# Ordering of expert row gathers, row scatter-adds and the first expert weight loads in the MoE phase

A Trainium2 kernel in raw Bass, reviewed for correctness before it was run.

## The reference

~~~python
import math
import jax
import jax.numpy as jnp
from jax import lax
import numpy as np
D_MODEL = 1024
BATCH = 1
SEQ = 1024
DEPTH = 1
DN_HEAD_DIM = 64
DN_WIDTH = D_MODEL // 4
DN_HEADS = DN_WIDTH // DN_HEAD_DIM
DN_CONV = 4
DN_CHUNK = 64
AT_HEAD_DIM = 64
AT_WIDTH = D_MODEL // 2
AT_HEADS = AT_WIDTH // AT_HEAD_DIM
WINDOWS = ((128, 1), (512, 4), (2048, 16))
AT_BLOCK = 128
N_BUCKETS = 32
MAX_DISTANCE = 2048
CV_WIDTH = D_MODEL // 4
CV_KERNEL = 31
MIX_WIDTH = DN_WIDTH + AT_WIDTH + CV_WIDTH
N_IN = 4 * DN_WIDTH + 2 * DN_HEADS + 3 * AT_WIDTH + 2 * CV_WIDTH
N_GROUPS = 4
EXPERTS_PER_GROUP = 8
N_EXPERTS = N_GROUPS * EXPERTS_PER_GROUP
TOP_K = 2
D_EXPERT = D_MODEL // 2
MOE_BLOCK = 128
NEG_INF = -1e30
EPS = 1e-6
kernel_name = 'hymba_style_deltanet_dilated_conformer_hmoe'
def _rms_norm(x, g):
    xf = x.astype(jnp.float32)
    return (xf * lax.rsqrt(jnp.mean(xf * xf, axis=-1, keepdims=True) + EPS) * g).astype(x.dtype)
def _layer_norm(x, g, b):
    xf = x.astype(jnp.float32)
    mu = jnp.mean(xf, axis=-1, keepdims=True)
    var = jnp.mean(jnp.square(xf - mu), axis=-1, keepdims=True)
    return ((xf - mu) * lax.rsqrt(var + EPS) * g + b).astype(x.dtype)
def _l2norm(x):
    return x * lax.rsqrt(jnp.sum(x * x, axis=-1, keepdims=True) + EPS)
def _causal_depthwise_conv(x, w):
    width, ch = w.shape
    return lax.conv_general_dilated(x, w[:, None, :], window_strides=(1,), padding=[(width - 1, 0)],
                                    dimension_numbers=('NWC', 'WIO', 'NWC'), feature_group_count=ch)
def _chunked_gated_delta_rule(q, k, v, g, beta):
    bsz, heads, seq, dk = q.shape
    dv = v.shape[-1]
    n = seq // DN_CHUNK
    q, k, v = (t.reshape(bsz, heads, n, DN_CHUNK, t.shape[-1]) for t in (q, k, v))
    g, beta = (t.reshape(bsz, heads, n, DN_CHUNK) for t in (g, beta))
    G = jnp.cumsum(g, axis=-1)
    idx = jnp.arange(DN_CHUNK)
    causal = idx[:, None] >= idx[None, :]
    strict = idx[:, None] > idx[None, :]
    decay = jnp.exp(jnp.where(causal, G[..., :, None] - G[..., None, :], -jnp.inf))
    kb = k * beta[..., None]
    a_mat = jnp.where(strict, jnp.einsum('bhnid,bhnjd->bhnij', kb, k) * decay, 0.0)
    eye = jnp.eye(DN_CHUNK, dtype=a_mat.dtype)
    t_mat = lax.linalg.triangular_solve(a_mat + eye, jnp.broadcast_to(eye, a_mat.shape),
                                        left_side=True, lower=True, unit_diagonal=True)
    e_g = jnp.exp(G)[..., None]
    w_mat = t_mat @ (kb * e_g)
    u_mat = t_mat @ (v * beta[..., None])
    qk = jnp.einsum('bhnid,bhnjd->bhnij', q, k) * decay
    q_dec = q * e_g
    k_dec = k * jnp.exp(G[..., -1:] - G)[..., None]
    g_last = jnp.exp(G[..., -1])[..., None, None]
    def step(state, xs):
        w_c, u_c, qk_c, qd_c, kd_c, gl_c = xs
        v_new = u_c - w_c @ state
        o_c = qd_c @ state + qk_c @ v_new
        state = state * gl_c + jnp.swapaxes(kd_c, -1, -2) @ v_new
        return state, o_c
    xs = tuple(jnp.moveaxis(t, 2, 0) for t in (w_mat, u_mat, qk, q_dec, k_dec, g_last))
    state0 = jnp.zeros((bsz, heads, dk, dv), q.dtype)
    _, o = lax.scan(step, state0, xs)
    return jnp.moveaxis(o, 0, 2).reshape(bsz, heads, seq, dv)
def _gated_deltanet(q, k, v, z, a, b, conv_w, a_log, dt_bias, out_norm):
    out_dtype = q.dtype
    bsz, seq, _ = q.shape
    qkv = jax.nn.silu(_causal_depthwise_conv(jnp.concatenate([q, k, v], axis=-1), conv_w))
    q, k, v = jnp.split(qkv, 3, axis=-1)
    def heads(t):
        return t.reshape(bsz, seq, DN_HEADS, DN_HEAD_DIM).transpose(0, 2, 1, 3).astype(jnp.float32)
    q, k, v = heads(q), heads(k), heads(v)
    q = _l2norm(q) * (DN_HEAD_DIM ** -0.5)
    k = _l2norm(k)
    beta = jnp.swapaxes(jax.nn.sigmoid(b.astype(jnp.float32)), 1, 2)
    g = -jnp.exp(a_log.astype(jnp.float32)) * jax.nn.softplus(a.astype(jnp.float32) + dt_bias.astype(jnp.float32))
    g = jnp.swapaxes(g, 1, 2)
    o = jnp.swapaxes(_chunked_gated_delta_rule(q, k, v, g, beta), 1, 2)
    zf = z.reshape(bsz, seq, DN_HEADS, DN_HEAD_DIM).astype(jnp.float32)
    o = _rms_norm(o, out_norm.astype(jnp.float32)) * jax.nn.silu(zf)
    return o.reshape(bsz, seq, DN_WIDTH).astype(out_dtype)
def _t5_bucket(dist):
    max_exact = N_BUCKETS // 2
    d = jnp.maximum(dist, 1).astype(jnp.float32)
    log_bucket = max_exact + (jnp.log(d / max_exact) / math.log(MAX_DISTANCE / max_exact)
                              * (N_BUCKETS - max_exact)).astype(jnp.int32)
    return jnp.where(dist < max_exact, dist, jnp.minimum(log_bucket, N_BUCKETS - 1))
def _dilated_band_attention(q, k, v, rel_bias, window, dilation):
    bsz, seq, heads, hd = q.shape
    n_back = window // dilation
    length = seq // dilation
    padded = -(-length // AT_BLOCK) * AT_BLOCK
    nb = padded // AT_BLOCK
    bs = bsz * dilation
    def strided(t):
        t = t.reshape(bsz, length, dilation, heads, hd).transpose(0, 2, 1, 3, 4)
        return t.reshape(bs, length, heads, hd)
    qs = jnp.pad(strided(q), ((0, 0), (0, padded - length), (0, 0), (0, 0))).reshape(bs, nb, AT_BLOCK, heads, hd)
    def band(t):
        t = jnp.pad(strided(t), ((0, 0), (AT_BLOCK, padded - length), (0, 0), (0, 0)))
        t = t.reshape(bs, nb + 1, AT_BLOCK, heads, hd)
        return jnp.concatenate([t[:, :-1], t[:, 1:]], axis=2)
    kb, vb = band(k), band(v)
    rel = jnp.arange(AT_BLOCK)[:, None] + AT_BLOCK - jnp.arange(2 * AT_BLOCK)[None, :]
    key_idx = (jnp.arange(nb)[:, None] - 1) * AT_BLOCK + jnp.arange(2 * AT_BLOCK)[None, :]
    valid = ((rel >= 0) & (rel <= n_back))[None] & (key_idx >= 0)[:, None, :]
    bias = rel_bias[_t5_bucket(dilation * jnp.clip(rel, 0, n_back))]
    scores = jnp.einsum('bnqhd,bnkhd->bnhqk', qs, kb) + jnp.transpose(bias, (2, 0, 1))
    scores = jnp.where(valid[None, :, None], scores, NEG_INF)
    m = jnp.max(scores, axis=-1, keepdims=True)
    p = jnp.exp(scores - m)
    s = jnp.sum(p, axis=-1)
    o = jnp.einsum('bnhqk,bnkhd->bnqhd', p, vb) / jnp.swapaxes(s, 2, 3)[..., None]
    lse = jnp.swapaxes(m[..., 0] + jnp.log(s), 2, 3)
    def unstrided(t):
        t = t.reshape(bsz, dilation, padded, *t.shape[3:])[:, :, :length]
        t = jnp.swapaxes(t, 1, 2)
        return t.reshape(bsz, seq, *t.shape[3:])
    return unstrided(o), unstrided(lse)
def _dilated_attention(q, k, v, q_norm, k_norm, rel_bias):
    out_dtype = q.dtype
    bsz, seq, _ = q.shape
    def heads(t):
        return t.reshape(bsz, seq, AT_HEADS, AT_HEAD_DIM)
    q = _rms_norm(heads(q), q_norm).astype(jnp.float32) * (AT_HEAD_DIM ** -0.5)
    k = _rms_norm(heads(k), k_norm).astype(jnp.float32)
    v = heads(v).astype(jnp.float32)
    table = rel_bias.astype(jnp.float32)
    outs, lses = [], []
    for window, dilation in WINDOWS:
        o_g, lse_g = _dilated_band_attention(q, k, v, table, window, dilation)
        outs.append(o_g)
        lses.append(lse_g)
    weights = jax.nn.softmax(jnp.stack(lses), axis=0)
    o = jnp.einsum('gbsh,gbshd->bshd', weights, jnp.stack(outs))
    return o.reshape(bsz, seq, AT_WIDTH).astype(out_dtype)
def _conformer_conv(u, dw, dw_b, ln_g, ln_b):
    a, gate = jnp.split(u, 2, axis=-1)
    y = a * jax.nn.sigmoid(gate)
    y = _causal_depthwise_conv(y, dw) + dw_b
    y = _layer_norm(y, ln_g, ln_b)
    return jax.nn.silu(y)
def _hierarchical_moe(h, rg_w, rg_b, re_w, re_b, w_gate, w_up, w_down):
    bsz, seq, d = h.shape
    xt = h.reshape(-1, d)
    n_tok = xt.shape[0]
    g_logits = (xt @ rg_w).astype(jnp.float32) + rg_b.astype(jnp.float32)
    g_sel = jnp.argmax(g_logits, axis=-1)
    p_group = jnp.take_along_axis(jax.nn.softmax(g_logits, axis=-1), g_sel[:, None], axis=-1)
    e_logits = ((xt @ re_w).astype(jnp.float32) + re_b.astype(jnp.float32)).reshape(n_tok, N_GROUPS, EXPERTS_PER_GROUP)
    e_logits = jnp.take_along_axis(e_logits, g_sel[:, None, None], axis=1)[:, 0]
    top_v, top_i = lax.top_k(e_logits, TOP_K)
    gate = p_group * jax.nn.softmax(top_v, axis=-1)
    expert_id = g_sel[:, None] * EXPERTS_PER_GROUP + top_i
    n_assign = n_tok * TOP_K
    flat_e = expert_id.reshape(-1)
    order = jnp.argsort(flat_e)
    sorted_e = flat_e[order]
    tok = order // TOP_K
    counts = jnp.bincount(flat_e, length=N_EXPERTS)
    padded = (counts + MOE_BLOCK - 1) // MOE_BLOCK * MOE_BLOCK
    pad_end = jnp.cumsum(padded)
    pad_start = pad_end - padded
    start = jnp.cumsum(counts) - counts
    dest = pad_start[sorted_e] + jnp.arange(n_assign) - start[sorted_e]
    n_blocks = n_assign // MOE_BLOCK + N_EXPERTS
    buf = jnp.zeros((n_blocks * MOE_BLOCK, d), xt.dtype).at[dest].set(xt[tok])
    block_expert = jnp.minimum(jnp.searchsorted(pad_end, jnp.arange(n_blocks) * MOE_BLOCK, side='right'), N_EXPERTS - 1)
    def expert_block(args):
        xb, e = args
        hb = jax.nn.silu(xb @ w_gate[e]) * (xb @ w_up[e])
        return hb @ w_down[e]
    yb = lax.map(expert_block, (buf.reshape(n_blocks, MOE_BLOCK, d), block_expert))
    y_sorted = yb.reshape(-1, d)[dest] * gate.reshape(-1)[order][:, None].astype(xt.dtype)
    out = jnp.zeros((n_tok, d), xt.dtype).at[tok].add(y_sorted)
    return out.reshape(bsz, seq, d)
def setup_inputs(seed: int = 0) -> dict:
    key = jax.random.key(seed)
    ks = jax.random.split(key, 24)
    L = DEPTH
    def nrm(k, shape, scale):
        return jax.random.normal(k, shape, jnp.float32) * scale
    dt = jnp.exp(jax.random.uniform(ks[5], (L, DN_HEADS), minval=math.log(1e-3), maxval=math.log(1e-1)))
    return {
        'x': nrm(ks[0], (BATCH, SEQ, D_MODEL), 1.0),
        'norm_mix': 1.0 + nrm(ks[1], (L, D_MODEL), 0.02),
        'w_in': nrm(ks[2], (L, D_MODEL, N_IN), D_MODEL ** -0.5),
        'dn_conv': nrm(ks[3], (L, DN_CONV, 3 * DN_WIDTH), DN_CONV ** -0.5),
        'dn_a_log': jnp.log(jax.random.uniform(ks[4], (L, DN_HEADS), minval=1.0, maxval=16.0)),
        'dn_dt_bias': dt + jnp.log(-jnp.expm1(-dt)),
        'dn_out_norm': 1.0 + nrm(ks[6], (L, DN_HEAD_DIM), 0.02),
        'at_q_norm': 1.0 + nrm(ks[7], (L, AT_HEAD_DIM), 0.02),
        'at_k_norm': 1.0 + nrm(ks[8], (L, AT_HEAD_DIM), 0.02),
        'rel_bias': nrm(ks[9], (N_BUCKETS, AT_HEADS), 0.5),
        'cv_dw': nrm(ks[10], (L, CV_KERNEL, CV_WIDTH), CV_KERNEL ** -0.5),
        'cv_dw_bias': nrm(ks[11], (L, CV_WIDTH), 0.02),
        'cv_ln_g': 1.0 + nrm(ks[12], (L, CV_WIDTH), 0.02),
        'cv_ln_b': nrm(ks[13], (L, CV_WIDTH), 0.02),
        'w_out': nrm(ks[14], (L, MIX_WIDTH, D_MODEL), MIX_WIDTH ** -0.5),
        'norm_ffn': 1.0 + nrm(ks[15], (L, D_MODEL), 0.02),
        'router_group_w': nrm(ks[16], (L, D_MODEL, N_GROUPS), D_MODEL ** -0.5),
        'router_group_b': nrm(ks[17], (L, N_GROUPS), 0.01),
        'router_expert_w': nrm(ks[18], (L, D_MODEL, N_EXPERTS), D_MODEL ** -0.5),
        'router_expert_b': nrm(ks[19], (L, N_EXPERTS), 0.01),
        'ex_gate': nrm(ks[20], (L, N_EXPERTS, D_MODEL, D_EXPERT), D_MODEL ** -0.5),
        'ex_up': nrm(ks[21], (L, N_EXPERTS, D_MODEL, D_EXPERT), D_MODEL ** -0.5),
        'ex_down': nrm(ks[22], (L, N_EXPERTS, D_EXPERT, D_MODEL), D_EXPERT ** -0.5),
    }
def reference(x, norm_mix, w_in, dn_conv, dn_a_log, dn_dt_bias, dn_out_norm, at_q_norm, at_k_norm,
              rel_bias, cv_dw, cv_dw_bias, cv_ln_g, cv_ln_b, w_out, norm_ffn, router_group_w,
              router_group_b, router_expert_w, router_expert_b, ex_gate, ex_up, ex_down):
    splits = [DN_WIDTH] * 4 + [DN_HEADS] * 2 + [AT_WIDTH] * 3 + [2 * CV_WIDTH]
    offsets = [int(o) for o in np.cumsum(splits)[:-1]]
    for layer in range(DEPTH):
        h = _rms_norm(x, norm_mix[layer])
        proj = h @ w_in[layer]
        dq, dk, dv, dz, da, db, aq, ak, av, cu = jnp.split(proj, offsets, axis=-1)
        y_dn = _gated_deltanet(dq, dk, dv, dz, da, db, dn_conv[layer], dn_a_log[layer],
                               dn_dt_bias[layer], dn_out_norm[layer])
        y_at = _dilated_attention(aq, ak, av, at_q_norm[layer], at_k_norm[layer], rel_bias)
        y_cv = _conformer_conv(cu, cv_dw[layer], cv_dw_bias[layer], cv_ln_g[layer], cv_ln_b[layer])
        mixed = jnp.concatenate([y_dn, y_at, y_cv], axis=-1).astype(x.dtype)
        x = x + mixed @ w_out[layer]
        h = _rms_norm(x, norm_ffn[layer])
        x = x + _hierarchical_moe(h, router_group_w[layer], router_group_b[layer], router_expert_w[layer],
                                  router_expert_b[layer], ex_gate[layer], ex_up[layer], ex_down[layer])
    return x
_drawn_inputs = setup_inputs
def setup_inputs(seed=0):
    import zlib
    import numpy as np
    out = dict(_drawn_inputs(seed))
    spreads = {}
    factors = {'dn_out_norm': 12.251,
     'at_q_norm': 8.0,
     'at_k_norm': 6.009,
     'cv_ln_g': 11.572,
     'cv_ln_b': 4.465,
     'router_group_b': 17.519,
     'router_expert_b': 12.344,
     'norm_ffn': 3.178}
    for name, (base, spread) in spreads.items():
        noise = np.random.default_rng([zlib.crc32(name.encode()), seed]).standard_normal(out[name].shape)
        drawn = base * np.exp(spread * noise) if base else spread * noise
        out[name] = jnp.asarray(drawn.astype(out[name].dtype))
    for name, factor in factors.items():
        out[name] = (out[name] * factor).astype(out[name].dtype)
    return out
~~~

## The kernel before

This version passed the check below.

Parts that the change does not touch are left out, as marked.

~~~python
import math
from contextlib import ExitStack
import numpy as np
import concourse.bass as bass
from concourse import mybir
F32 = mybir.dt.float32
U32 = mybir.dt.uint32
ALU = mybir.AluOpType
ACT = mybir.ActivationFunctionType
AX = mybir.AxisListType
P = 128
SEQ = 1024
D = 1024
TILES = SEQ // P
KC = D // P
EPS = 1e-6
NEG = -1e30
DN_HEADS, HD = 4, 64
DN_W = DN_HEADS * HD
DN_TAPS = 4
AT_HEADS = 8
AT_W = AT_HEADS * HD
CV_W = 256
CV_TAPS = 31
N_IN = 4 * DN_W + 2 * DN_HEADS + 3 * AT_W + 2 * CV_W
WINDOWS = ((128, 1), (512, 4), (2048, 16))
N_BUCKETS, MAX_DISTANCE = 32, 2048
GROUPS, PER_GROUP = 4, 8
EXPERTS = GROUPS * PER_GROUP
DE = D // 2
FC = DE // P
NREL = SEQ + P
LEVELS = 7
C_ID, C_TRI, C_ONE, C_NEG, C_LVL = 0, P, 2 * P, 3 * P, 4 * P
C_BD = C_LVL + LEVELS * P
C_IOTA = C_BD + P
C_E = C_IOTA + P
C_J = C_E + EXPERTS
C_TOK = C_J + 8
C_HALF = C_TOK + TILES
C_J128 = C_HALF + 8
C_THR = C_J128 + 8
C_EJ = C_THR + 8
NCONST = C_EJ + 256
HALF = P // 2
PASSES = ([("whole", 0, 0), ("whole", 1, 1), ("second", 0, 1), ("halves", 16, 17),
# ... lines 47 to 50 left out
NP = len(PASSES)
EXTRA = 18
SLOTS = NP + EXTRA
RANKED = EXPERTS + 4
# ... lines 55 to 57 left out
COLUMN = [pass_column(n) for n in range(NP)]
def weight_loads():
    order = []
    for _, left, right in PASSES:
        order += [s for s in (left, right) if s not in order]
    order = list(dict.fromkeys(order))
    last = [max(n for n, pas in enumerate(PASSES) if s in pas[1:]) for s in order]
    issues = []
    for n, s in enumerate(order):
        freed = last[n - 3] if n >= 3 else None
        for m, part in enumerate(("gate", "up", "down")):
            after = n - 10 if freed is None else freed + (0.3, 0.6, 2.0)[m]
            issues.append((after, n, m, part, s, freed))
    return order, sorted(issues)
LOAD_ORDER, WEIGHT_ISSUES = weight_loads()
LOADED_AS = {s: n for n, s in enumerate(LOAD_ORDER)}
M_KEY, M_SAME, M_EYE, M_PLACE = 0, EXPERTS, 2 * EXPERTS, 3 * EXPERTS
NMOE = M_PLACE + RANKED
P_CVW = 0
P_DNW = P_CVW + 2 * CV_TAPS
P_GMIX = P_DNW + 6 * DN_TAPS
P_CVB = P_GMIX + KC
P_LNG = P_CVB + 2
P_LNB = P_LNG + 2
P_QN = P_LNB + 2
P_KN = P_QN + 1
P_ALOG = P_KN + 1
P_DT = P_ALOG + DN_HEADS
P_ON = P_DT + DN_HEADS
P_RB = P_ON + HD
P_RBIAS = P_RB + 36
NPARAM = P_RBIAS + GROUPS + EXPERTS
def shape_constants():
# ... lines 91 to 103 left out
    cols.append(np.broadcast_to(np.tile(np.arange(EXPERTS), 8), (P, 256)))
    return np.ascontiguousarray(np.concatenate([np.asarray(c, np.float32) for c in cols], 1))
def order_constants():
    part, e = np.arange(P)[:, None], np.arange(EXPERTS)[None, :]
    mine = part % EXPERTS
    column = np.arange(RANKED)[None, :]
    second = column >= EXPERTS
    sorted_as = column - EXPERTS * second
    takes = (sorted_as % 2 == mine // (EXPERTS // 2)) & (second == (part // EXPERTS % 2 == 1))
    cols = [np.broadcast_to(EXPERTS - 1.0 - e, (P, EXPERTS)), (e // (EXPERTS // 2) == mine // (EXPERTS // 2)),
            (e == mine), np.where(takes, sorted_as // 2, -1)]
# ... lines 115 to 137 left out
STEPS = projection_steps()
FIRST_QK = 28
FIRST_V = FIRST_QK + 2 * TILES
O_CU = N_IN - 2 * CV_W
WGROUPS = [(O_CU, 512), (0, 512), (512, 520), (1032, 512), (1544, 512), (2056, 512)]
GW = 520
DN_PIECES = (["split", "ss", "qkn", "norm", "gram", "inv1"]
             + [f"{s}{lv}" for lv in range(1, LEVELS) for s in ("x", "y")]
             + ["carry", "fresh", "emit", "osum", "onorm", "out"])
DN_LAG = len(DN_PIECES) // 2
# ... lines 148 to 186 left out
def build(nc, a, out, debug_stop=None):
    ctx = ExitStack()
    with ctx:
        def sem(name):
            return ctx.enter_context(nc.semaphore(name))
        arena = ctx.enter_context(nc.sbuf_tensor("arena", [P, 53200], F32))
        ps = ctx.enter_context(nc.psum_tensor("ps", [P, 8, 512], F32))
        def cut(at, *dims):
            size = int(np.prod(dims))
            flat = arena[:, at:at + size]
            if len(dims) == 1:
# ... lines 198 to 201 left out
        A, B, C, DV, E, F, G, H, I, J = 0, 8192, 16512, 24704, 28800, 34964, 41108, 43220, 45328, 47376
# ... lines 203 to 216 left out
        K = J + NCONST + NPARAM
# ... lines 218 to 237 left out
        AM = cut(E + 3072, 2, 4, P)
        T = cut(E + 4096, 4, P)
# ... lines 240 to 246 left out
        R = cut(K + 1792, DN_W)
# ... lines 248 to 288 left out
        r1 = A + 6144
        zero256 = cut(r1, 256)
        otmp = cut(r1 + 256, 256)
        slots = cut(r1 + 512, SLOTS)
# ... lines 293 to 300 left out
        tok_b = cut(r1 + 856, 2).bitcast(U32)
        dst_t = cut(r1 + 862, 2)
        row_b = cut(r1 + 858, 2).bitcast(U32)
        gate_b = cut(r1 + 1006, 2).bitcast(U32)
# ... lines 305 to 319 left out
        assert moe_at + 964 <= B
        tok_t = cut(r1 + 1000, 2)
        WSIZE = KC * DE
        w_gate = [cut(at, KC, DE) for at in (E, C, B + WSIZE)]
# ... lines 324 to 331 left out
        gates_dram = nc.dram_tensor("gate_by_choice", [2 * SEQ, 1], F32).ap()
        h2_dram = nc.dram_tensor("h2_rows", [SEQ, D], F32).ap()
# ... lines 334 to 349 left out
        Z = small[:, 16:32].rearrange("p (u h) -> p u h", u=2)
# ... lines 351 to 365 left out
        bias_dram = nc.dram_tensor("bias_by_distance", [AT_HEADS, NREL], F32).ap()
# ... lines 367 to 448 left out
        experts_known = sem("experts_known")
        weights_in = {part: [sem(f"{part}_in{n}") for n in range(3)] for part in ("gate", "up", "down")}
        extra_in = [sem(f"extra_in{n}") for n in range(2)]
        extra_down_in = [sem(f"extra_down_in{n}") for n in range(2)]
        rows_in = [sem(f"rows_in{n}") for n in range(2)]
        idx_copied = sem("idx_copied")
        rows_turned = sem("rows_turned")
# ... lines 456 to 470 left out
        def at_least(eng, s, value):
            if not isinstance(value, int) or value > 0:
                eng.wait_ge(s, value)
        def buffer_of(s):
            return LOADED_AS[s] % 3
        def weights_landed(s):
            return 16 * (LOADED_AS[s] // 3 + 1)
        def extras_loop(eng, body):
            more = eng.value_load(n_ov[0:1, 0:1], min_val=0, max_val=EXTRA)
            with eng.Fori(0, EXTRA // 2) as pair:
                for u in range(2):
                    with eng.If(more > 2 * pair + u):
                        body(2 * pair + u + NP, u, pair)
        def act_taken(step):
            glu = [n for n, s in enumerate(STEPS[:step + 1]) if s[1] == "glu"]
            return (dve_took, len(glu)) if STEPS[step][1] == "glu" else (act_took, step + 1 - len(glu))
        group_end = {g: max(n for n, s in enumerate(STEPS) if s[0] == g) + 1 for g in range(6)}
        pe_marks = {p: [p] for p in DN_PIECES if p not in ("ss", "qkn", "osum", "onorm")}
        pe_marks["split"] = ["split", "gb"]
        for lv in range(1, LEVELS - 1):
            pe_marks[f"y{lv}"] = [f"T{lv}", f"y{lv}"]
        act_marks = {"split": ["split", "decay"], "norm": ["norm"], "fresh": ["fresh"], "out": ["out"],
                     **{f"x{lv}": [f"x{lv}"] for lv in range(1, LEVELS)}}
        dve_marks = {**{p: [p] for p in ("ss", "qkn", "inv1", "carry", "emit", "osum", "onorm")}, "gram": ["gram", "am0", "qkD"],
                     **{f"y{lv}": ([f"T{lv}"] if lv < LEVELS - 1 else []) + [f"y{lv}"] for lv in range(1, LEVELS)}}
        pool_marks = {"split": ["tg", "sq"], "ss": ["rs"], "qkn": ["kb", "kdvb"], "gram": ["am1"],
                      **{f"x{lv}": [f"am{lv + 1}"] for lv in range(1, LEVELS - 1)}, "emit": ["osq"], "osum": ["ors"]}
        SCHEDULE = mixer_schedule()
        def in_order(marks):
            return [(ev[1], m) for ev in SCHEDULE if ev[0] == "dn" for m in marks.get(DN_PIECES[ev[2]], [])]
        PE_ORDER, ACT_ORDER, DVE_ORDER, POOL_ORDER = (in_order(m) for m in (pe_marks, act_marks, dve_marks, pool_marks))
        def pe_at(i, mark):
            return PE_ORDER.index((i, mark)) + 1
        def act_at(i, mark):
            return ACT_ORDER.index((i, mark)) + 1
        def dve_at(i, mark):
            return DVE_ORDER.index((i, mark)) + 1
        def pool_at(i, mark):
            return POOL_ORDER.index((i, mark)) + 1
        TURNS = []
        for ev in SCHEDULE:
            if ev[0] == "turn":
                TURNS += [("p", ev[1], g, c) for g, c in turn_groups(ev[1])]
            elif ev[0] == "att_out":
                TURNS.append(("o", ev[1], 0, 4))
        TAKER = ["v" if (n % 2) else "a" for n in range(len(TURNS))]
        def taken(idx):
            who = TAKER[idx]
            return (s_turned_a if who == "a" else s_turned_v), TAKER[:idx + 1].count(who)
        first_turn = {}
        last_turn = {}
        for n, (kind, m, g, c) in enumerate(TURNS):
            first_turn.setdefault((kind, m), n)
            last_turn[(kind, m)] = n
        def att_place(group):
            return mixT_at[:, group // 2, group % 2 * 512:(group % 2 + 1) * 512].rearrange("p (c n) -> p c n", c=4)
        block = ctx.enter_context(nc.Block())
        @block.sync
        def _(sp):
            sp.dma_start(cst, a["constants"]).then_inc(consts_in, 16)
            for t in range(TILES):
                sp.dma_start(x_all[:, t, :], a["x"][t * P:(t + 1) * P, :]).then_inc(x_in[t], 16)
            for g, (c0, width) in enumerate(WGROUPS):
                if g >= 2:
                    sp.wait_ge(proj_done, group_end[g - 2])
                sp.dma_start(wb[:, g % 2, :, 0:width],
                             a["w_in"][:, c0:c0 + width].rearrange("(k p) n -> p k n", p=P)).then_inc(w_in_sem[g % 2], 16)
                if g == 0:
                    sp.dma_start(tabE[0:N_BUCKETS + 1, :], a["distances"]).then_inc(onehot_in, 16)
            sp.wait_ge(proj_done, len(STEPS))
            sp.wait_ge(bias_out, 16)
            sp.dma_start(moe_c, a["order"]).then_inc(order_in, 16)
            for pair in range(AT_HEADS // 2):
                if pair >= 2:
                    sp.wait_ge(s_max, 2 * TILES * (pair - 1))
                src = bass.AP(tensor=bias_dram.tensor, offset=2 * pair * NREL, ap=[[1, P], [NREL, 2], [1, SEQ]])
                sp.dma_start(slab[:, pair % 2], src).then_inc(slab_in[pair % 2], 16)
            n_att = TILES * AT_HEADS
            sp.wait_ge(s_max, 3 * 2 * TILES)
            for k in range(KC):
                sp.dma_start(w_out[k], a["w_out"][k * P:(k + 1) * P, :]).then_inc(w_out_in, 16)
            sp.wait_ge(s_values, n_att)
            sp.wait_ge(s_turned_a, TAKER.count("a"))
            sp.wait_ge(s_turned_v, TAKER.count("v"))
            sp.dma_start(g_ffn, a["norm_ffn"]).then_inc(ffn_in, 16)
            sp.dma_start(router, a["router"].rearrange("(k p) n -> p k n", p=P)).then_inc(ffn_in, 16)
            for t in range(2):
                sp.dma_start(xs[:, t, :], a["x"][t * P:(t + 1) * P, :]).then_inc(xs_in[t], 16)
            sp.wait_ge(d_dve, len(DVE_ORDER))
            sp.wait_ge(d_pe, len(PE_ORDER))
            for t in range(TILES):
                sp.wait_ge(x2_done, t + 1)
                sp.dma_start(out[t * P:(t + 1) * P, :], xs[:, t % 2, :]).then_inc(x2_out[t % 2], 16)
                sp.wait_ge(h2_done, t + 1)
                sp.dma_start(h2_dram[t * P:(t + 1) * P, :], h2s[:, t % 2, :]).then_inc(h2_out[t % 2], 16)
                if t + 2 < TILES:
                    sp.wait_ge(x2_out[t % 2], 16 * (t // 2 + 1))
                    sp.wait_ge(x2_sq, t + 1)
                    sp.dma_start(xs[:, t % 2, :], a["x"][(t + 2) * P:(t + 3) * P, :]).then_inc(xs_in[t % 2], 16)
            places = {"gate": w_gate, "up": w_up, "down": w_down}
            used = {"gate": gate_mm, "up": up_mm, "down": down_mm}
            def load_weights(part, buf, expert, landed):
                return sp.dma_start(places[part][buf], a[f"ex_{part}"][bass.ds(expert, 1), :, :]
                                    .rearrange("e (k p) n -> p (e k) n", p=P)).then_inc(landed, 16)
            sp.wait_ge(out_mm, TILES)
            sp.wait_ge(experts_known, 1)
            for _, n, _, part, s, freed in WEIGHT_ISSUES:
                if freed is not None:
                    sp.wait_ge(used[part], freed + 1)
                if (n, part) == (2, "up"):
                    for u in range(2):
                        sp.wait_ge(x2_out[u], 16 * TILES // 2)
                    sp.wait_ge(x2_sq, TILES)
                    sp.wait_ge(route_v, 1)
                if (n, part) == (2, "down"):
                    sp.wait_ge(gates_done, 1)
                expert = sp.value_load(expert_of[0:1, s:s + 1], min_val=0, max_val=EXPERTS - 1)
                load_weights(part, n % 3, expert, weights_in[part][n % 3])
            sp.wait_ge(extras_ready, 1)
            def extra_weights(slot, u, pair):
                expert = sp.value_load(ov_e[0:1, bass.ds(2 * pair + u, 1)], min_val=0, max_val=EXPERTS - 1)
                sp.wait_ge(up_mm, slot - 1)
                load_weights("gate", u, expert, extra_in[u])
                load_weights("up", u, expert, extra_in[u])
                sp.wait_ge(down_mm, slot - 1)
                load_weights("down", u, expert, extra_down_in[u])
            extras_loop(sp, extra_weights)
            sp.wait_ge(y_all_out, 1)
        @block.tensor
        def _(pe):
            mm, tr = nc.tensor.matmul, nc.tensor.transpose
            pe.wait_ge(consts_in, 16)
            for t in range(TILES):
                pe.wait_ge(h_scaled, t + 1)
                if t >= 2:
                    pe.wait_ge(hT_done, 2 * (t - 1))
                for half in range(2):
                    for c in range(4):
                        k = 4 * half + c
                        last = tr(ps[:, 2 * (t % 2) + half, c * P:(c + 1) * P], x_all[:, t, k * P:(k + 1) * P], ident)
                    last.then_inc(hT_turned, 1)
            pe.wait_ge(params_in, 16)
            pe.wait_ge(onehot_in, 16)
            for c in range(3):
                last = mm(ps[0:AT_HEADS, 5 + c, 0:384], par[0:N_BUCKETS + 1, P_RB:P_RB + AT_HEADS],
                          tabE[0:N_BUCKETS + 1, c * 384:(c + 1) * 384], start=True, stop=True)
            last.then_inc(table_mm, 1)
            pe.wait_ge(hT_done, 2 * TILES)
            def turn_qk(j):
                pe.wait_ge(qk_normed, j + 1)
                if j >= 2:
                    pe.wait_ge(qk_out, j - 1)
                for c in range(4):
                    last = tr(ps[:, 4 + j % 2, c * P:(c + 1) * P], stage[:, j % 2, c * P:(c + 1) * P], ident)
                last.then_inc(qk_turned, 1)
            def project(n):
                g, kind, c, m = STEPS[n]
                if g != STEPS[max(n - 1, 0)][0] or n == 0:
                    pe.wait_ge(w_in_sem[g % 2], 16 * (g // 2 + 1))
                if n < FIRST_V:
                    bank = n % 4
                    if n >= 4:
                        pe.wait_ge(*act_taken(n - 4))
                else:
                    bank = (6, 7, 3)[m % 3]
                    if m >= 2:
                        pe.wait_ge(*act_taken(n - 3))
                w = wb[:, g % 2]
                for k in range(KC):
                    f = dict(start=(k == 0), stop=(k == KC - 1))
                    if kind in ("gate", "glu", "dn"):
                        col = {"gate": 2 + c, "glu": c, "dn": c % 4}[kind] * P
                        last = mm(ps[:, bank, :], w[:, k, col:col + P], hT[:, k, m * 512:(m + 1) * 512], **f)
                    elif kind == "z":
                        last = mm(ps[:, bank, 0:264], hT[:, k, m * P:(m + 1) * P], w[:, k, 256:520], **f)
                    else:
                        last = mm(ps[:, bank, :], hT[:, k, m * P:(m + 1) * P], w[:, k, 0:512], **f)
                last.then_inc(proj_done, 1)
            for n in range(FIRST_V):
                project(n)
                if n == 19:
                    pe.wait_ge(tap_done, 2 * CV_TAPS)
                    for half in range(2):
                        for c2 in range(2):
                            last = mm(ps[:, 6 + half, :], ones, yc[:, c2, half * 512:(half + 1) * 512],
                                      start=(c2 == 0), stop=(c2 == 1))
                    last.then_inc(cv_mean, 1)
                if n == 22:
                    pe.wait_ge(cv_squared, 2)
                    for half in range(2):
                        for c2 in range(2):
                            last = mm(ps[:, 6 + half, :], ones, ypad[:, c2, half * 512:(half + 1) * 512],
                                      start=(c2 == 0), stop=(c2 == 1))
                    last.then_inc(cv_var, 1)
                if n > FIRST_QK and n - FIRST_QK - 1 < 16:
                    turn_qk(n - FIRST_QK - 1)
                if n == FIRST_QK + 7:
                    pe.wait_ge(gate_v, 4)
                    pe.wait_ge(cv_varsb, 1)
                    mm(ps[:, 6, 0:32], tri, g_col, start=True, stop=True)
                    mm(ps[:, 6, 32:64], ones, g_col, start=True, stop=True).then_inc(cv_mean, 1)
            D0, D1, D2, PV, TB = 0, 1, 2, 3, 4
            def dn(i, k):
                if k >= len(DN_PIECES):
                    return
                piece = DN_PIECES[k]
                if piece == "split":
                    if i == 0:
                        pe.wait_ge(dn_silu, 6)
                        pe.wait_ge(*act_taken(FIRST_V - 2))
                        pe.wait_ge(gate_a, 5)
                    else:
                        pe.wait_ge(d_dve, dve_at(i - 1, "y3"))
                    for c in range(6):
                        last = tr(ps[:, c // 4, (c % 4) * P:(c % 4 + 1) * P], dconv[:, c, i * P:(i + 1) * P], ident)
# ... lines 686 to 718 left out
                elif piece[0] == "x":
                    lv = int(piece[1:])
                    pe.wait_ge(d_pool, pool_at(i, f"am{lv}"))
                    pe.wait_ge(d_dve, dve_at(i, f"T{lv - 1}" if lv > 1 else "inv1"))
# ... lines 723 to 731 left out
                elif piece[0] == "y":
                    lv = int(piece[1:])
                    pe.wait_ge(d_act, act_at(i, f"x{lv}"))
                    pe.wait_ge(d_dve, dve_at(i, f"y{lv - 1}" if lv > 1 else "inv1"))
# ... lines 736 to 906 left out
            def turn_rows(slot, u, landed):
                pe.wait_ge(rows_in[u], landed)
                at_least(pe, rowsT_a, slot)
                at_least(pe, rowsT_v, slot)
# ... lines 911 to 919 left out
            def times_weights(to, rowsT, n_k, weights, left, right, cols):
# ... lines 921 to 927 left out
                return last
            def landed_for(part, n):
                for s in dict.fromkeys(PASSES[n][1:]):
                    pe.wait_ge(weights_in[part][buffer_of(s)], weights_landed(s))
                return buffer_of(PASSES[n][1]), buffer_of(PASSES[n][2])
            def gate_up(n):
# ... lines 934 to 938 left out
                at_least(pe, act_done, n)
                landed_for("up", n)
                times_weights(3, hgT[:, n % 2], KC, w_up, left, right, slice(0, DE)).then_inc(up_mm, 1)
            def down(n):
# ... lines 943 to 975 left out
        def _(v):
# ... lines 977 to 1077 left out
            def dn(i, k):
# ... lines 1079 to 1110 left out
                elif piece[0] == "y":
                    lv = int(piece[1:])
                    if lv < LEVELS - 1:
                        v.wait_ge(d_pe, pe_at(i, f"T{lv}"))
# ... lines 1115 to 1149 left out
            for ev in SCHEDULE:
                if ev[0] == "scores":
                    n = ev[1]
                    pair, i, hh = attention_step(n)
                    L = (i + 1) * P
# ... lines 1155 to 1284 left out
            nc.vector.memset(before[:, 0, :], 0.0)
            nc.vector.memset(zero256, 0.0)
            nc.vector.drain()
            for t in range(TILES + 3):
# ... lines 1289 to 1333 left out
            def rows_left():
# ... lines 1335 to 1352 left out
                nc.vector.drain()
                nc.vector.tensor_tensor_scan(slot_of, active, zero256, 0.0, ALU.add, ALU.add)
                nc.vector.drain()
                nc.vector.tensor_copy(n_ov[:, 0:1], slot_of[:, 255:256])
# ... lines 1357 to 1404 left out
        def _(act):
# ... lines 1406 to 1515 left out
            for ev in SCHEDULE:
# ... lines 1517 to 1520 left out
                elif ev[0] == "scores":
                    n = ev[1]
                    L = (attention_step(n)[1] + 1) * P
# ... lines 1524 to 1572 left out
                act.wait_ge(rows_turned, slot + 1)
                at_least(act, up_mm, slot - 1)
                f(hgT[:, u, 0:4, :], ps[:, 0, :].rearrange("p (k n) -> p k n", k=4), ACT.Copy).then_inc(rowsT_a, 1)
            def gate(slot):
                act.wait_ge(gate_mm, slot + 1)
                at_least(act, act_done, slot)
                f(silu_g, ps[:, 2, :], ACT.Silu).then_inc(silu_done, 1)
            def put_act(slot):
                act.wait_ge(act_turned, slot + 1)
                at_least(act, down_mm, slot)
                f(actT.rearrange("p k n -> p (k n)"), ps[:, 4, :], ACT.Copy).then_inc(actT_done, 1)
            act.wait_ge(gates_done, 1)
            with nc.allow_non_contiguous_dma(reason="one gate of a choice per element"):
                act.dma_start(gates_dram.rearrange("(c t p) o -> p (c t o)", c=2, t=TILES), gates.rearrange("p c t -> p (c t)"))\
                   .then_inc(gates_out, 16)
            rowsT(0, 0)
            for n in range(NP):
                gate(n)
                if n + 1 < NP:
                    rowsT(n + 1, (n + 1) % 2)
                put_act(n)
            def extra(slot, u, pair):
                rowsT(slot, u)
                gate(slot)
                put_act(slot)
            act.wait_ge(extras_ready, 1)
            extras_loop(act, extra)
        @block.gpsimd
        def _(pool):
            tt, ts = nc.gpsimd.tensor_tensor, nc.gpsimd.tensor_scalar
            pool.wait_ge(consts_in, 16)
            for t in range(TILES):
                pool.wait_ge(sumsq_done, t + 1)
                ts(ss[:, t:t + 1], ss[:, t:t + 1], 1.0 / D, EPS, ALU.mult, ALU.add).then_inc(meansq_done, 1)
                pool.wait_ge(meansq_done, t + 1)
                tt(rs[:, t:t + 1], ss[:, t:t + 1], half_neg[:, 0:1], ALU.pow).then_inc(rms_done, 1)
            for j in range(16):
                pool.wait_ge(*act_taken(FIRST_QK + j))
                if j:
                    pool.wait_ge(qk_ss, j)
                tt(sqb, stage[:, j % 2, :], stage[:, j % 2, :], ALU.mult).then_inc(qk_sq, 1)
                pool.wait_ge(qk_ss, j + 1)
                if j >= 2:
                    pool.wait_ge(qk_normed, j - 1)
                tt(rs2[:, j % 2, :], ss2[:, j % 2, :], half_neg, ALU.pow).then_inc(qk_rs, 1)
            pool.wait_ge(qk_turned, 16)
            pool.wait_ge(gate_a, 5)
            def dn(i, k):
                if k >= len(DN_PIECES):
                    return
                piece = DN_PIECES[k]
                ti = slice(4 * i, 4 * i + 4)
                h4 = lambda x: x.rearrange("p (h d) -> p h d", d=HD)
                if piece == "split":
                    if i:
                        pool.wait_ge(d_pe, pe_at(i - 1, "gb"))
                    for h in range(4):
                        last = ts(Tg[:, h, :], tri, g_col[:, 4 * i + h:4 * i + h + 1], None, ALU.mult)
                    last.then_inc(d_pool, 1)
                    pool.wait_ge(d_act, act_at(i, "split"))
                    if i:
                        pool.wait_ge(d_dve, dve_at(i - 1, "ss"))
                    if i >= 2:
                        pool.wait_ge(d_dve, dve_at(i - 2, "osum"))
                    tt(dsq, tok[:, 0:512], tok[:, 0:512], ALU.mult).then_inc(d_pool, 1)
                elif piece == "ss":
                    pool.wait_ge(d_dve, dve_at(i, "ss"))
                    tt(drs, dss, half_neg, ALU.pow).then_inc(d_pool, 1)
                elif piece == "qkn":
                    pool.wait_ge(d_dve, dve_at(i, "qkn"))
                    if i:
                        pool.wait_ge(d_pe, pe_at(i - 1, "norm"))
                    if i >= 2:
                        pool.wait_ge(d_pe, pe_at(i - 2, "emit"))
                    tt(h4(kb), h4(tok[:, 256:512]), bc_h(beta[:, ti]), ALU.mult).then_inc(d_pool, 1)
                    tt(h4(kd[i % 2]), h4(tok[:, 256:512]), bc_h(ekd[:, ti]), ALU.mult)
                    tt(h4(vb[i % 2]), h4(tok[:, 512:768]), bc_h(beta[:, ti]), ALU.mult)
                    nc.gpsimd.drain().then_inc(d_pool, 1)
                elif piece == "gram":
                    pool.wait_ge(d_dve, dve_at(i, "gram"))
                    if i:
                        pool.wait_ge(d_pe, pe_at(i - 1, f"x{LEVELS - 1}"))
                    tt(AM[:, 1], At, bc_f(lvl(1), 4), ALU.mult).then_inc(d_pool, 1)
                elif piece[0] == "x" and int(piece[1:]) < LEVELS - 1:
                    lv = int(piece[1:]) + 1
                    if lv == 2:
                        pool.wait_ge(d_dve, dve_at(i, "inv1"))
                    else:
                        pool.wait_ge(d_pe, pe_at(i, f"x{lv - 2}"))
                    tt(AM[:, lv % 2], At, bc_f(lvl(lv), 4), ALU.mult).then_inc(d_pool, 1)
                elif piece == "emit":
                    pool.wait_ge(d_dve, dve_at(i, "emit"))
                    tt(dsq[:, 0:256], o1, o1, ALU.mult).then_inc(d_pool, 1)
                elif piece == "osum":
                    pool.wait_ge(d_dve, dve_at(i, "osum"))
                    tt(drs[:, 0:4], dss[:, 0:4], half_neg[:, 0:4], ALU.pow).then_inc(d_pool, 1)
            for ev in SCHEDULE:
                if ev[0] == "dn":
                    dn(ev[1], ev[2])
            pool.wait_ge(d_dve, len(DVE_ORDER))
            for t in range(TILES):
                pool.wait_ge(x2_sq, t + 1)
                ts(ss[:, t:t + 1], ss[:, t:t + 1], 1.0 / D, EPS, ALU.mult, ALU.add).then_inc(x2_ms, 1)
                pool.wait_ge(x2_ms, t + 1)
                tt(rs[:, t:t + 1], ss[:, t:t + 1], half_neg[:, 0:1], ALU.pow).then_inc(x2_rs, 1)
            def gather(slot, u, rows):
                at_least(pool, rows_turned, slot - 1)
                tt(tok_t[:, u:u + 1], zero256[:, 0:1], zero256[:, 0:1], ALU.add)
                nc.gpsimd.drain()
                nc.gpsimd.indirect_dma_start(hg[:, u, :], None, h2_dram, bass.IndirectOffsetOnAxis(ap=rows, axis=0),
                                             bounds_check=SEQ - 1, oob_is_err=False).then_inc(rows_in[u], 16)
            def fetch_gates(to, places):
                nc.gpsimd.indirect_dma_start(to, None, gates_dram, bass.IndirectOffsetOnAxis(ap=places, axis=0),
                                             bounds_check=2 * SEQ - 1, oob_is_err=False).then_inc(row_gate_in, 16)
            def add_rows(slot, u, before, rows):
                pool.wait_ge(y_v, slot + 1)
                at_least(pool, y_out[1 - u], before)
                tt(dst_t[:, u:u + 1], zero256[:, 0:1], zero256[:, 0:1], ALU.add)
                nc.gpsimd.drain()
                nc.gpsimd.indirect_dma_start(out, bass.IndirectOffsetOnAxis(ap=rows, axis=0), ys[:, u, :], None,
                                             bounds_check=SEQ - 1, oob_is_err=False, compute_op=ALU.add).then_inc(y_out[u], 16)
            def rows_of(n):
                return tok_of[:, COLUMN[n]:COLUMN[n] + 1]
            def add_pass(n):
                add_rows(n, n % 2, 16 * ((n + 1) // 2), rows_of(n))
            pool.wait_ge(hg_zero, 1)
            pool.wait_ge(slots_ready, 1)
            for u in range(2):
                pool.wait_ge(h2_out[u], 16 * TILES // 2)
                pool.wait_ge(x2_out[u], 16 * TILES // 2)
            gather(0, 0, rows_of(0))
            gather(1, 1, rows_of(1))
            pool.wait_ge(gates_out, 16)
            for n in range(NP):
                if n + 2 < NP:
                    gather(n + 2, n % 2, rows_of(n + 2))
                if n:
                    add_pass(n - 1)
                    pool.wait_ge(row_gate_in, 16 * n)
                fetch_gates(row_gate[:, n:n + 1], dst_of[:, COLUMN[n]:COLUMN[n] + 1])
            add_pass(NP - 1)
            pool.wait_ge(y_out[(NP - 1) % 2], 16 * ((NP - 1) // 2 + 1))
            def extra(slot, u, pair):
                nc.gpsimd.tensor_copy(tok_b[:, u:u + 1], tok_of[:, bass.ds(slot, 1)])
                nc.gpsimd.tensor_copy(gate_b[:, u:u + 1], dst_of[:, bass.ds(slot, 1)])
                nc.gpsimd.drain()
                gather(slot, u, tok_b[:, u:u + 1])
                fetch_gates(row_gate[:, NP + u:NP + u + 1], gate_b[:, u:u + 1])
                add_rows(slot, u, 16 * (pair + NP // 2 + u), tok_b[:, u:u + 1])
                pool.wait_ge(y_out[u], 16 * (pair + NP // 2 + 1))
            pool.wait_ge(extras_ready, 1)
            extras_loop(pool, extra)
            nc.gpsimd.drain().then_inc(y_all_out, 1)
def lay_out(inputs):
    f = {k: np.asarray(v) for k, v in inputs.items()}
    cols = [f["cv_dw"][0].T.reshape(2, P, CV_TAPS).transpose(1, 0, 2).reshape(P, -1),
            f["dn_conv"][0].T.reshape(6, P, DN_TAPS).transpose(1, 0, 2).reshape(P, -1),
            f["norm_mix"][0].reshape(KC, P).T,
            f["cv_dw_bias"][0].reshape(2, P).T, f["cv_ln_g"][0].reshape(2, P).T, f["cv_ln_b"][0].reshape(2, P).T,
            np.tile(f["at_q_norm"][0], 2)[:, None], np.tile(f["at_k_norm"][0], 2)[:, None],
            np.broadcast_to(f["dn_a_log"][0], (P, DN_HEADS)), np.broadcast_to(f["dn_dt_bias"][0], (P, DN_HEADS)),
            np.broadcast_to(f["dn_out_norm"][0], (P, HD))]
    table = np.ones((P, 36), np.float32)
    table[:N_BUCKETS, :AT_HEADS] = f["rel_bias"]
    cols.append(table)
    cols.append(np.broadcast_to(np.concatenate([f["router_group_b"][0], f["router_expert_b"][0]]), (P, GROUPS + EXPERTS)))
    return {
        "x": f["x"].reshape(SEQ, D), "constants": shape_constants(), "distances": distance_constants(),
        "params": np.ascontiguousarray(np.concatenate(cols, 1)), "order": order_constants(),
        "w_in": f["w_in"].reshape(D, N_IN), "w_out": f["w_out"].reshape(D, D),
        "norm_ffn": np.ascontiguousarray(np.broadcast_to(f["norm_ffn"][0], (P, D))),
        "router": np.ascontiguousarray(np.concatenate([f["router_group_w"][0], f["router_expert_w"][0]], 1)),
        "ex_gate": f["ex_gate"][0], "ex_up": f["ex_up"][0], "ex_down": f["ex_down"][0],
    }
def kernel(**inputs):
    import concourse.bacc as _bacc
    from concourse.bass_utils import run_bass_kernel_spmd as _run
    arrays = lay_out(inputs)
    nc = _bacc.Bacc("TRN2", target_bir_lowering=False, num_devices=1)
    args = {k: nc.dram_tensor(f"in_{k}", v.shape, mybir.dt.from_np(v.dtype), kind="ExternalInput").ap()
            for k, v in arrays.items()}
    out = nc.dram_tensor("out", [SEQ, D], F32, kind="ExternalOutput").ap()
    build(nc, args, out)
    r = _run(nc, [{f"in_{k}": v for k, v in arrays.items()}], core_ids=[0])
    return r.results[0]["out"].reshape(1, SEQ, D)
~~~

## The change

The change shortens the path to the first expert pass. After the first gate weights are issued, the sync queue holds back the remaining weight loads until the first gathered block of token rows has landed, so that small transfer does not share the DMA engines with megabytes of weights. On GpSimd, the dummy add and drain before each gather and scatter-add are moved into a helper. They are kept only where the preceding wait compares against a register value, inside the loop over extra slots; the statically unrolled passes issue the indirect DMA straight after their waits.

~~~diff
--- before.py
+++ after.py
@@ -576,8 +576,10 @@
             sp.wait_ge(experts_known, 1)
             for _, n, _, part, s, freed in WEIGHT_ISSUES:
                 if freed is not None:
                     sp.wait_ge(used[part], freed + 1)
+                if (n, part) == (0, "up"):
+                    sp.wait_ge(rows_in[0], 16)
                 if (n, part) == (2, "up"):
                     for u in range(2):
                         sp.wait_ge(x2_out[u], 16 * TILES // 2)
                     sp.wait_ge(x2_sq, TILES)
@@ -1674,22 +1676,25 @@
                 pool.wait_ge(x2_sq, t + 1)
                 ts(ss[:, t:t + 1], ss[:, t:t + 1], 1.0 / D, EPS, ALU.mult, ALU.add).then_inc(x2_ms, 1)
                 pool.wait_ge(x2_ms, t + 1)
                 tt(rs[:, t:t + 1], ss[:, t:t + 1], half_neg[:, 0:1], ALU.pow).then_inc(x2_rs, 1)
+            def behind_register_wait(scratch):
+                tt(scratch, zero256[:, 0:1], zero256[:, 0:1], ALU.add)
+                nc.gpsimd.drain()
             def gather(slot, u, rows):
                 at_least(pool, rows_turned, slot - 1)
-                tt(tok_t[:, u:u + 1], zero256[:, 0:1], zero256[:, 0:1], ALU.add)
-                nc.gpsimd.drain()
+                if not isinstance(slot, int):
+                    behind_register_wait(tok_t[:, u:u + 1])
                 nc.gpsimd.indirect_dma_start(hg[:, u, :], None, h2_dram, bass.IndirectOffsetOnAxis(ap=rows, axis=0),
                                              bounds_check=SEQ - 1, oob_is_err=False).then_inc(rows_in[u], 16)
             def fetch_gates(to, places):
                 nc.gpsimd.indirect_dma_start(to, None, gates_dram, bass.IndirectOffsetOnAxis(ap=places, axis=0),
                                              bounds_check=2 * SEQ - 1, oob_is_err=False).then_inc(row_gate_in, 16)
             def add_rows(slot, u, before, rows):
                 pool.wait_ge(y_v, slot + 1)
                 at_least(pool, y_out[1 - u], before)
-                tt(dst_t[:, u:u + 1], zero256[:, 0:1], zero256[:, 0:1], ALU.add)
-                nc.gpsimd.drain()
+                if not isinstance(slot, int):
+                    behind_register_wait(dst_t[:, u:u + 1])
                 nc.gpsimd.indirect_dma_start(out, bass.IndirectOffsetOnAxis(ap=rows, axis=0), ys[:, u, :], None,
                                              bounds_check=SEQ - 1, oob_is_err=False, compute_op=ALU.add).then_inc(y_out[u], 16)
             def rows_of(n):
                 return tok_of[:, COLUMN[n]:COLUMN[n] + 1]
~~~

## The check

The check is the build for the chip, then a run in the instruction-level simulator with its race detector on. The run must end, and the outputs must be finite and agree with the reference within bounds. The ways it can end:

A. it passes
B. a data race: two accesses to the same memory (SBUF, PSUM or DRAM) that nothing orders, a PSUM bank conflict among them
C. a semaphore race: a wait that different increments can meet, or an increment or clear that is not ordered with a wait and can change what the wait sees
D. deadlock or hang: instructions wait on each other for ever, whether the build finds the cycle, the simulator stops, or the run times out
E. NaN or inf turns up in an output or on the way
F. wrong values: finite, but they differ from the reference by more than the check allows
G. a read of memory that was never written or still holds another tile's data, or an access out of bounds
H. the build refuses the kernel: no space, an operand or instruction that the hardware rules do not allow, or a check of the builder such as low-precision accumulation
I. the chip stops the program with an error

## The review, before the run

**New wait on the sync queue (deadlock).** `WEIGHT_ISSUES` gives loads 0, 1 and 2 the keys -10, -9 and -8, so the order is gate 0, then the new `sp.wait_ge(rows_in[0], 16)`, then up 0, down 0, gate 1 and so on.

- The wait needs `gather(0, 0, ...)`. With slot 0, `at_least(pool, rows_turned, -1)` emits nothing.
- GpSimd first waits on `hg_zero`, `slots_ready`, and `h2_out[u]` and `x2_out[u]` at 64.
- Sync issues all eight `x2_out` and eight `h2_out` stores in the tile loop above the weight loop. Each semaphore's 4 × 16 = 64 comes from stores issued before sync can block at the new wait.
- `slots_ready` and `hg_zero` come from code not shown. The visible consumer of weight semaphores is `landed_for` on TensorE. Pass 0 cannot multiply before its rows are gathered, so routing should not need weights. No cycle appears.
- The later holds on `route_v` and `gates_done` belong to load 2, below the new wait.

**The semaphore the new wait uses.** `rows_in[0]` gets 16 from gather 0, then 16 from gather 2 and later even slots.

- The hazard would be two gathers in flight on it. The Trainium skill's page "DMA: Bandwidth & Descriptors" warns that a shared count can fill early from the later transfer.
- Gather 2 waits `rows_turned >= 1`. TensorE raises that after `pe.wait_ge(rows_in[u], landed)` for slot 0. Gather 2 therefore starts only once the count is a full 16, and the value 16 can only mean gather 0.
- Gather 2 is not ordered after sync's own wait, so sync may observe more than 16. For a monotonic `wait_ge` that is harmless. A detector demanding that order would object, so this place deserves the least trust.

**Weight buffers.** The change only delays loads. Write-after-read guards such as `sp.wait_ge(used[part], freed + 1)` stay. TensorE still waits on `weights_in`, whose counts are unchanged.

**Removed add and drain, gather side.**

- `hg[:, u, :]` was last read by the transposes of slot-2, ordered by `rows_turned >= slot - 1`. For slots 0 and 1 the earlier write is the zero fill, ordered by `hg_zero`.
- The indices `tok_of` are ordered by `slots_ready`, and `h2_dram` by `h2_out`.
- All of these are waits in GpSimd's own instruction stream before the DMA. The same skill page says semaphore waits happen on the issuing sequencer before dispatch, so no compute instruction is needed in between.
- Existing code already relies on this: `pool.wait_ge(row_gate_in, 16 * n)` directly precedes `fetch_gates`, and sync and ScalarE issue DMAs directly after waits.

**Removed add and drain, scatter-add side.**

- `ys[:, u, :]` is ordered by `y_v >= n + 1`.
- Accumulates into `out` must not overlap. Pass n waits `y_out[1 - u] >= 16 * ((n + 1) // 2)`. For n = 1 that is 16, for n = 2 it is 16 on the other semaphore, for n = 3 it is 32. Each value is the completion of pass n-1, so the chain is total.
- The original rows of `out` are covered by `x2_out` at 64.

**Did the drain order earlier GpSimd compute?** The last GpSimd arithmetic before the gathers writes `ss` and `rs`, which carry `x2_ms` and `x2_rs`. The static passes contain no GpSimd compute that produces an index. In the extras, the copies into `tok_b` and `gate_b` keep their own `nc.gpsimd.drain()`.

**Loop over extras.** `slot` is `2 * pair + u + NP` with a loop register, so `isinstance(slot, int)` is false and the old sequence is emitted. In static passes `n` is a Python int. `tok_t` and `dst_t` are visible only as scratch, so skipping their writes leaves no unwritten read in the shown code.

**Numerics, shapes and PSUM.** Unchanged; every DMA has the same operands, bounds checks and counts.

Chances: A 0.87, B 0.03, C 0.04, D 0.03, E 0.005, F 0.01, G 0.005, H 0.01, I 0.00.

Forecast: A.

## The result

The version passed the check. It also gave the right result on a Trainium2 chip.

## An earlier try

An earlier version of this change failed with a data race:

~~~text
RaceCondition: Single-core race (core 0)
WRITE(arena) without proper synchronization with prior op WRITE(arena) which is Pool instruction #206, but this WRITE is only synchronized with Pool instructions through #205.
Prior Instruction I-10835 :  PL TensorTensor wait:S[x2_out1]>=64 out=[dt.float32@arena_set+7144:[[53200, 128], [1, 1]]] in=[dt.float32@arena_set+6144:[[53200, 128], [1, 1]], dt.float32@arena_set+6144:[[53200, 128], [1, 1]]] op=AluOpType.add 
Current Instruction I-10845 :  PL TensorTensor wait:S[rows_turned]>=1 out=[dt.float32@arena_set+7144:[[53200, 128], [1, 1]]] in=[dt.float32@arena_set+6144:[[53200, 128], [1, 1]], dt.float32@arena_set+6144:[[53200, 128], [1, 1]]] op=AluOpType.add 
~~~

From that version to this one:

~~~diff
--- before.py
+++ after.py
@@ -1671,30 +1671,35 @@
             for ev in SCHEDULE:
                 if ev[0] == "dn":
                     dn(ev[1], ev[2])
             pool.wait_ge(d_dve, len(DVE_ORDER))
             for t in range(TILES):
                 pool.wait_ge(x2_sq, t + 1)
                 ts(ss[:, t:t + 1], ss[:, t:t + 1], 1.0 / D, EPS, ALU.mult, ALU.add).then_inc(x2_ms, 1)
                 pool.wait_ge(x2_ms, t + 1)
                 tt(rs[:, t:t + 1], ss[:, t:t + 1], half_neg[:, 0:1], ALU.pow).then_inc(x2_rs, 1)
+            def behind_register_wait(scratch):
+                tt(scratch, zero256[:, 0:1], zero256[:, 0:1], ALU.add)
+                nc.gpsimd.drain()
             def gather(slot, u, rows):
                 at_least(pool, rows_turned, slot - 1)
-                tt(tok_t[:, u:u + 1], zero256[:, 0:1], zero256[:, 0:1], ALU.add)
+                if not isinstance(slot, int):
+                    behind_register_wait(tok_t[:, u:u + 1])
                 nc.gpsimd.indirect_dma_start(hg[:, u, :], None, h2_dram, bass.IndirectOffsetOnAxis(ap=rows, axis=0),
                                              bounds_check=SEQ - 1, oob_is_err=False).then_inc(rows_in[u], 16)
             def fetch_gates(to, places):
                 nc.gpsimd.indirect_dma_start(to, None, gates_dram, bass.IndirectOffsetOnAxis(ap=places, axis=0),
                                              bounds_check=2 * SEQ - 1, oob_is_err=False).then_inc(row_gate_in, 16)
             def add_rows(slot, u, before, rows):
                 pool.wait_ge(y_v, slot + 1)
                 at_least(pool, y_out[1 - u], before)
-                tt(dst_t[:, u:u + 1], zero256[:, 0:1], zero256[:, 0:1], ALU.add)
+                if not isinstance(slot, int):
+                    behind_register_wait(dst_t[:, u:u + 1])
                 nc.gpsimd.indirect_dma_start(out, bass.IndirectOffsetOnAxis(ap=rows, axis=0), ys[:, u, :], None,
                                              bounds_check=SEQ - 1, oob_is_err=False, compute_op=ALU.add).then_inc(y_out[u], 16)
             def rows_of(n):
                 return tok_of[:, COLUMN[n]:COLUMN[n] + 1]
             def add_pass(n):
                 add_rows(n, n % 2, 16 * ((n + 1) // 2), rows_of(n))
             pool.wait_ge(hg_zero, 1)
             pool.wait_ge(slots_ready, 1)
             for u in range(2):
~~~

## Which parts matter

Each of these was run through the same check:

- the change without its part at lines 580 to 580 (from `if (n, part) == (2, "up"):`) of the kernel before: passed the check
- the change without its part at lines 1690 to 1691 (from `tt(dst_t[:, u:u + 1], zero256[:, 0:1], zero256[:, 0:1], ALU.add)`) of the kernel before: passed the check

## Why

**The scratch writes decide between the earlier try and this version.** The earlier try dropped `nc.gpsimd.drain()` in `gather` but kept the add into `tok_t[:, u:u + 1]` in every static pass. Both accesses in the report lie at arena+7144, which is `tok_t` column 0: `r1` is 6144 and `tok_t` is cut at `r1 + 1000`.

- The prior write waits on `x2_out1 >= 64`, the last wait before `gather(0, 0, rows_of(0))`.
- The later write waits on `rows_turned >= 1`. `slot - 1` is 1 for slot 2, so it is `gather(n + 2, n % 2, ...)` at n = 0.
- Nothing but program order on GpSimd ordered the two adds. The report says the later write was ordered only through instruction #205, while the prior one was #206.

The kernel before had a drain between the two adds. This version has no static add at all, so the pair of writes no longer exists. In the extras loop `behind_register_wait` emits the add and the drain together. Removing only the drain was the slip that failed; removing both, or keeping both, passes.

**The scatter side can stand either way.** The change with the old add and drain left in `add_rows` also passed, so their removal there is not needed for correctness. Without them, `pool.wait_ge(y_v, slot + 1)` orders the read of `ys`. `at_least(pool, y_out[1 - u], before)` orders each accumulate behind the one before. The pass at n = 1 waits for 16 on `y_out[0]`, n = 2 for 16 on `y_out[1]`, and n = 3 for 32 on `y_out[0]`. With a count 16 too low, this wait alone would no longer cover the accumulate just before (not run).

**In the static passes the gather needs no more than its waits to pass.** `hg_zero`, `slots_ready`, and `h2_out[u]` and `x2_out[u]` at 64 precede slots 0 and 1. From slot 2 on, `rows_turned >= slot - 1` says that the block which last used `hg[:, u, :]` has been turned. The pass shows that the check accepts these waits when the indirect DMA follows them directly.

**The new wait on sync only delays.** The first keys in `WEIGHT_ISSUES` give gate 0, then up 0, so `sp.wait_ge(rows_in[0], 16)` sits behind one weight load. On sync, all eight `x2_out` and eight `h2_out` stores are issued above it. GpSimd's waits for 64 can therefore be met while sync stands at the new wait. The change without this wait passed too, so no access depends on it.

Had the wait been put above the tile loop, sync would stand at it with the `h2_out` stores still below. GpSimd could not get past `pool.wait_ge(h2_out[u], 16 * TILES // 2)`, if it got that far, with the gather still below, and neither could move on (not run).

The value 16 can mean only gather 0. Gather 2 waits for `rows_turned >= 1`, which TensorE raises after its own wait on `rows_in[0]`. Sync may see the count already above 16, and the detector accepted that.

**Not settled.** No run shows whether the add and drain are needed in the extras loop, where the wait value comes from a register. No run shown gives times, so the gain from the early rows or the shorter GpSimd stream is not shown.

## On a chip

This version also gave the right result on a Trainium2 chip, so for that run little is left open. A simulator pass alone would not show whether GpSimd's cores and the DMA engines finish in another order; the Trainium skill's page "GPSIMD Engine Reference" says that consecutive Pool instructions do not hold the cores together, so the waits and explicit drains must carry the order. Nothing shown says how many extra slots that run used, so how much it exercised the extras loop is open.

## The review in hindsight

The forecast was right. The deciding steps were that all `x2_out` and `h2_out` stores precede the new wait on sync, and that each DMA already stands behind waits in GpSimd's own stream, so "no compute instruction is needed in between". The run with the old add and drain left in `add_rows` and the run without the sync wait agree that neither part carries correctness.

The place it trusted least, a count on `rows_in[0]` that may pass 16 before sync looks, raised no report.

One argument was left out. The review asked whether the drain ordered earlier GpSimd compute and looked only at `ss`, `rs` and the index copies. It treated `tok_t` and `dst_t` as scratch and closed them with "leaves no unwritten read". The drain also ordered successive writes to the same scratch column, which is exactly what the earlier try broke. The conclusion still holds, because the static writes are gone and the loop keeps its drain. That argument would have completed the review: slots 0 and 2 share `tok_t[:, 0:1]`.

## What to carry to other kernels

When a drain is removed, list every access it ordered, including writes to scratch that nobody reads; here two unordered writes to one address on the same engine were reported as a race. A dummy instruction left in without its drain can race with its own earlier write, so check that before removing the drain alone. Before removing a dummy instruction and drain in front of a DMA, check that semaphore waits in the issuing engine's stream cover each operand, and whether any of them compares against a register, a case not tried here. When a wait is added to a queue, check that whatever that queue itself issues and the producer waits for, directly or through other engines, is issued above it.
